# A change to a kernel

A Trainium2 kernel in raw Bass. Each change is traced through the code before it is run; then its result is given, and at the end why.

## The inputs

From the reference program:

~~~python
D_MODEL = 1024
BATCH = 1
SEQ = 256
DEPTH = 1
DA_HEADS = 8
DA_HEAD_DIM = 64
DA_V_DIM = 2 * DA_HEAD_DIM
DA_QK_WIDTH = DA_HEADS * 2 * DA_HEAD_DIM
DA_V_WIDTH = DA_HEADS * DA_V_DIM
DA_Q_BLOCK = 128
SSD_D_INNER = 2 * D_MODEL
SSD_HEAD_DIM = 64
SSD_HEADS = SSD_D_INNER // SSD_HEAD_DIM
SSD_GROUPS = 4
SSD_HEADS_PER_GROUP = SSD_HEADS // SSD_GROUPS
SSD_D_STATE = 128
SSD_BC_WIDTH = SSD_GROUPS * SSD_D_STATE
SSD_XBC_WIDTH = SSD_D_INNER + 2 * SSD_BC_WIDTH
SSD_CONV = 4
SSD_CHUNK = 256
DT_MIN = 0.001
DT_MAX = 0.1
N_BRANCHES = 2
IN_SPLITS = (DA_QK_WIDTH, DA_QK_WIDTH, DA_V_WIDTH, SSD_D_INNER, SSD_XBC_WIDTH, SSD_HEADS, N_BRANCHES * D_MODEL)
IN_WIDTH = sum(IN_SPLITS)
PEER_N_KEYS = 128
PEER_N_EXPERTS = PEER_N_KEYS * PEER_N_KEYS
PEER_HEADS = 8
PEER_TOPK = 16
PEER_QUERY_DIM = 256
PEER_HALF_DIM = PEER_QUERY_DIM // 2
PEER_TOKEN_BLOCK = 512
ALPHA = (2 * DEPTH) ** 0.25
BETA = (8 * DEPTH) ** -0.25
EPS = 1e-5
DEPTH_2 = 2
N_MIXERS = 2
EPS_2 = 1e-6
D_QK = 64
def setup_inputs(seed=0):
    out = dict(first_inputs(seed))
    for name, value in second_inputs(seed + 1).items():
        if name != "x":
            out[name + "_2"] = value
    return out
def setup_inputs(seed=0):
    import zlib
    import numpy as np
    out = dict(_drawn_inputs(seed))
    spreads = {}
    factors = {'b_ada': 3.083,
     'conv_b': 8.0,
     'd_skip': 5.095,
     'ssd_norm_w': 3.871,
     'lambda_q1': 3.062,
     'lambda_k1': 6.973,
     'lambda_q2': 6.687,
     'lambda_k2': 8.0,
     'da_subln_w': 3.752,
     'norm_mix_g_2': 2.744,
     'final_norm_g_2': 2.83,
     'rec_conv_b_2': 3.11,
     'rec_b_a_2': 8.0,
     'rec_b_x_2': 8.0,
     'att_kv_norm_g_2': 8.0}
    for name, (base, spread) in spreads.items():
        noise = np.random.default_rng([zlib.crc32(name.encode()), seed]).standard_normal(out[name].shape)
        drawn = base * np.exp(spread * noise) if base else spread * noise
        out[name] = jnp.asarray(drawn.astype(out[name].dtype))
    for name, factor in factors.items():
        out[name] = (out[name] * factor).astype(out[name].dtype)
    return out
~~~

## The kernel

This version passes the check below. Parts that the changes do not touch are left out, as marked.

~~~python
import math
from contextlib import ExitStack
import concourse.bass as bass
import numpy as np
from concourse import mybir
F32 = mybir.dt.float32
U32 = mybir.dt.uint32
ALU = mybir.AluOpType
ACT = mybir.ActivationFunctionType
AX = mybir.AxisListType
P = 128
TOK = 256
TT = TOK // P
D = 1024
DC = D // P
COLS = 256
SLOTS = 4
TILE = DC * COLS
NEG = -3.0e38
FAR = 1.0e30
HEADS = 8
DA_SCALE = 64 ** -0.5
LAMBDA_INIT = 0.8 - 0.6 * math.exp(0.0)
SSD_HEADS = 32
GROUPS = 4
EPS = 1e-5
EPS_2 = 1e-6
ALPHA = 2.0 ** 0.25
TOPK = 16
EXPERTS = 128 * 128
RG_C = 8.0
H_ATT = 16
H_IDX = 8
ATT_SCALE = 64 ** -0.5
IDX_W_SCALE = (8 ** -0.5) * (64 ** -0.5)
KEEP = 64
BUCKETS = 32
WIDE = P + TOK
STREAM = [("q", 1, 4), ("k", 1, 4), ("v", 1, 4), ("xbc", 1, 12), ("z", 1, 8), ("g", 1, 8),
# ... lines 40 to 43 left out
def _number_tiles():
    tile, colt = 0, 0
    for name, groups, cols in STREAM:
        TILE0[name], COLT0[name] = tile, colt
        tile += groups * cols
        colt += 0 if name == "uk_uv" else cols
    return tile
N_TILES = _number_tiles()
PARAMS = [("b_ada", 48), ("conv_w", 96), ("conv_b", 24), ("ssd_norm_w", 16), ("d_skip", 16), ("subln", 1),
# ... lines 53 to 55 left out
ROWS = [("dt_bias", 32), ("a_log", 32), ("lambda_q1", 64), ("lambda_k1", 64), ("lambda_q2", 64), ("lambda_k2", 64)]
CONSTS = [("ident", P), ("ones", P), ("dist", WIDE), ("triu", TOK), ("iota", TOPK), ("flip", P)]
def offsets(table):
    at, out = 0, {}
    for name, n in table:
        out[name] = (at, at + n)
        at += n
    return out, at
def plan_jobs():
    jobs = ["mod_a"]
    jobs += [("s", 0, 0), ("s", 0, 1)]
    for h in range(HEADS):
        if h == 1:
            jobs.append("dt")
        if h == 4:
            jobs += ["mod_b", "cum0", "cum1"]
        jobs.append(("t", h))
        if h + 1 < HEADS:
            jobs += [("s", h + 1, 0), ("s", h + 1, 1)]
        jobs.append(("o", h))
    jobs += [("yn", h) for h in range(HEADS)]
    jobs += [("xs", i) for i in range(8)] + [("cb", g) for g in range(GROUPS)]
    jobs += [("cr", 0), ("cr", 1)]
    for pair in range(SSD_HEADS // 2):
        if pair + 1 < SSD_HEADS // 2:
            jobs += [("cr", 2 * pair + 2), ("cr", 2 * pair + 3)]
        jobs.append(("y", pair))
    jobs += [("gn", g) for g in range(GROUPS)]
    jobs += ["mean1", "var1"]
    jobs += [("h2", i) for i in range(4)]
    jobs += [("sc", c) for c in range(16)]
    jobs += ["mean2", "var2"]
    jobs += ["rms_mix0"] + [("rg", c) for c in range(8)] + ["rms_mlp0"]
    jobs += ["bv", "rms_mix1", "wi", "rms_c", "ctok"] + [("dot", h) for h in range(H_IDX)]
    jobs += [("ql", h) for h in range(H_ATT)]
    jobs += [("lg", 0), ("lg", 1)]
    for h in range(H_ATT):
        if h + 2 < H_ATT:
            jobs.append(("lg", h + 2))
        jobs += [("pt", h), ("ol", h)]
        if h % 2 == 1:
            jobs.append(("ot", h // 2))
    jobs += ["rms_mlp1", "rms_fin"]
    return {name: n for n, name in enumerate(jobs)}
JOBS = plan_jobs()
def beside_head(h):
    return [("xbc", t) for t in range(3 * h, 3 * h + 3)] if h < 4 else [("z", t) for t in range(2 * h - 8, 2 * h - 6)]
VALUES_BESIDE = [range(0), range(0), range(0), range(0), range(0, 2), range(2, 5), range(5, 8), range(8, 11)]
def program(nc, io):
    PO, NPAR = offsets(PARAMS)
    RO, NROW = offsets(ROWS)
    CO, NCON = offsets(CONSTS)
    ctx = ExitStack()
    with ctx:
        def sb(name, shape, dt=F32):
            return ctx.enter_context(nc.sbuf_tensor(name, shape, dt))
        sems = {}
        def S(name):
            if name not in sems:
                sems[name] = ctx.enter_context(nc.semaphore(name))
            return sems[name]
        ring = sb("ring", [P, SLOTS, TILE])
        X = sb("X", [P, DC, TOK])
        H = sb("H", [P, DC, TOK])
        PROJ = sb("PROJ", [P, 72, TOK])
        V = sb("V", [P, TT, D])
        CONV = sb("CONV", [P, 24, TOK])
        AUX = sb("AUX", [P, 32, TOK])
        SCR = sb("SCR", [P, 3840])
# ... lines 125 to 131 left out
        RS = AUX[:, 31, :]
        PS = ctx.enter_context(nc.psum_tensor("PS", [P, 8, 512], F32))
        def pc(name, i=0, n=1):
            a = PO[name][0] + i
            return par[:, a:a + n]
        def row(name):
            return rows[:, RO[name][0]:RO[name][1]]
        def cst(name, a=0, b=None):
            return con[:, CO[name][0] + a:CO[name][1] if b is None else CO[name][0] + b]
        ident, ones = cst("ident"), cst("ones")
        def flat(ap):
            return ap.rearrange("p a b -> p (a b)")
        def over(ap, n):
            return ap.rearrange("p (o k) -> p o k", o=1).broadcast_to([P, n, ap.shape[1]])
        def each(ap, n):
            return ap.rearrange("p a (b o) -> p a b o", o=1).broadcast_to([P, ap.shape[1], ap.shape[2], n])
        Q, K, Z, XBC, G = (PROJ[:, a:b, :] for a, b in ((0, 8), (8, 16), (16, 32), (32, 56), (56, 72)))
        YA, MIX, YS = PROJ[:, 0:8, :], PROJ[:, 8:16, :], PROJ[:, 32:48, :]
        SC = [[SCR[:, (2 * b + j) * WIDE:(2 * b + j + 1) * WIDE] for j in range(2)] for b in range(2)]
        AM = [SCR[:, (4 + b) * WIDE:(5 + b) * WIDE] for b in range(2)]
        AT = [SCR[:, (6 + b) * WIDE:(7 + b) * WIDE] for b in range(2)]
        AB = [SCR[:, (8 + b) * WIDE:(9 + b) * WIDE] for b in range(2)]
        adaW = AUX[:, :, :].rearrange("p (s k) n -> p s k n", s=SLOTS)
        adaE = PROJ[:, 8:40, :].rearrange("p (s k) n -> p s k n", s=SLOTS)
        def ada_done(i, s):
            return 4 * DC * i + 2 * DC * (s // 2) + 2 * (DC - 1) + s % 2 + 1
        XDT = flat(AUX[:, 0:16, :]).rearrange("p (t n) -> p t n", t=TT)
        CB = flat(AUX[:, 16:22, :]).rearrange("p (g n) -> p g n", g=GROUPS)
        SEG = flat(AUX[:, 22:28, :]).rearrange("p (b n) -> p b n", n=WIDE)
        dt_, dtA, cum, dtx, dty, dtz, arow = (dts[:, i] for i in range(7))
        def bank(job):
            return PS[:, 4 + JOBS[job] % 4, :]
        def wait_made(e, job):
            n = JOBS[job]
            e.wait_ge(S(f"job_made{n % 4}"), n // 4 + 1)
        def made(ins, job):
            ins.then_inc(S(f"job_made{JOBS[job] % 4}"), 1)
        def wait_taken(e, job):
            n = JOBS[job]
            e.wait_ge(S(f"job_taken{n % 4}"), n // 4 + 1)
        def taken(ins, job):
            ins.then_inc(S(f"job_taken{JOBS[job] % 4}"), 1)
        def open_bank(e, job):
            n = JOBS[job]
            if n >= 4:
                e.wait_ge(S(f"job_taken{n % 4}"), n // 4)
            return PS[:, 4 + n % 4, :]
        def colt(name, t):
            return COLT0[name] + t
        def acc(n, c):
            return PS[:, n % 2, c * TOK:(c + 1) * TOK]
        def wait_column(e, name, t, groups=1):
            last = TILE0[name] + t * groups + groups - 1
            e.wait_ge(S(f"tile_used{last % SLOTS}"), last // SLOTS + 1)
        def evacuated(ins, name, t):
            ins.then_inc(S(f"pair_taken{colt(name, t) % 2}"), 1)
        def wait_evacuated(e, name, t):
            n = colt(name, t)
            e.wait_ge(S(f"pair_taken{n % 2}"), 2 * (n // 2 + 1))
# ... lines 191 to 194 left out
            def __init__(self, eng, name):
                self.eng, self.sem, self.n = eng, S(name), 0
            def did(self, ins):
                ins.then_inc(self.sem, 1)
                self.n += 1
            def settle(self):
                self.eng.wait_ge(self.sem, self.n)
        UV = [flat(AUX[:, 8 * i:8 * i + 8, :]) for i in range(4)] + \
             [flat(CONV[:, 8 * i:8 * i + 8, :]) for i in range(3)] + [flat(V[:, :, :])]
        NB = len(UV)
        SPT = HEADS * TOPK
        SLOTS_ALL = TT * SPT
        ND = 4
        H2T = flat(PROJ[:, 0:8, :]).rearrange("p (t n) -> p t n", t=TT)
        QT = PROJ[:, 16:32, :]
        SCO = flat(PROJ[:, 32:48, :]).rearrange("p (t c n) -> p t c n", t=TT, c=16)
        CAND = flat(PROJ[:, 48:64, :]).rearrange("p (t n) -> p t n", t=TT)
        HOT = flat(PROJ[:, 64:66, :]).rearrange("p (j a b) -> p j a b", j=2, a=TOPK)
        TV = SCR[:, 0:512].rearrange("p (t c k) -> p t c k", t=TT, c=16)
        TI = SCR[:, 512:1024].bitcast(U32).rearrange("p (t c k) -> p t c k", t=TT, c=16)
        TIF = SCR[:, 1024:1536].rearrange("p (t c k) -> p t c k", t=TT, c=16)
        TS = SCR[:, 1536:1792].rearrange("p (t h k) -> p t h k", t=TT, h=HEADS)
        TP = SCR[:, 1792:2048].bitcast(U32).rearrange("p (t h k) -> p t h k", t=TT, h=HEADS)
        RANK = SCR[:, 2048:2080].bitcast(U32).rearrange("p (j k) -> p j k", j=2)
        RANKF = SCR[:, 2304:2336].rearrange("p (j k) -> p j k", j=2)
        KEYS = SCR[:, 2816:2848].rearrange("p (j k) -> p j k", j=2)
        EIDX = SCR[:, 3328:3584].bitcast(U32).rearrange("p (t n) -> p t n", t=TT)
        GT = SCR[:, 3584:3840].rearrange("p (t h k) -> p t h k", t=TT, h=HEADS)
        GS_ = small[:, 128:144]
        EPS_COL, EPS2_COL = small[:, 225:226], small[:, 226:227]
        H_GAIN, H_SHIFT, X_GAIN, X_SHIFT = (small[:, a:a + 8] for a in (96, 104, 112, 120))
        DOT = small[:, 176:192]
        GEL = small[:, 192:208]
        W16 = small[:, 208:224]
        PRODS = [flat(PROJ[:, 8 + 4 * i:12 + 4 * i, :]) for i in range(2)]
        DIAG = [PROJ[:, 66 + i // 2, P * (i % 2):P * (i % 2) + P] for i in range(ND)]
        gflat = GT.rearrange("p t h k -> p t (h k)")
        def slot_done(e, n):
            e.wait_ge(S(f"uv_used{n % NB}"), n // NB + 1)
        def y_chunk(t, c):
            return PS[:, (2 if t == 0 else 0) + c // 4, P * (c % 4):P * (c % 4) + P]
        GATE, XR, XCV, RR, II, AA, T1, YR = (PROJ[:, 8 * i:8 * i + 8, :] for i in range(8))
        RGW = flat(CONV[:, 0:16, :]).rearrange("p (g n i m) -> p g n i m", g=2, n=8, i=2)
        HID = PROJ[:, 0:32, :]
        RL = [PROJ[:, 32 + i, :] for i in range(8)]
        SQ2 = PROJ[:, 64:72, :]
        BIAS = flat(CONV[:, :, :]).rearrange("p (h n) -> p h n", h=H_ATT)
        QT2, QI, KI, CR, CN = PROJ[:, 0:8, :], PROJ[:, 8:12, :], PROJ[:, 12, :], PROJ[:, 13, :], PROJ[:, 14, :]
        CTOK = PROJ[:, 15, :].rearrange("p (t c) -> p t c", t=TT)
        QLAT = PROJ[:, 16:32, :]
        w8 = flat(PROJ[:, 32:56, :]).rearrange("p (n k) -> p n k", k=WIDE)
        SCW, TMP, TMP2, MSK = w8[:, 0, :], w8[:, 1, :], w8[:, 2, :], w8[:, 3, :]
        PR = [w8[:, 4 + i, :] for i in range(4)]
        PT = [w8[:, 8 + i, :] for i in range(2)]
        OL = [w8[:, 10 + i, 0:TOK] for i in range(4)]
        OT = PROJ[:, 56:64, :]
        WI = small[:, 0:16].rearrange("p (t h) -> p t h", t=TT)
        BVS = AUX[0:16, 0:2, :].rearrange("p a b -> p (a b)")
        WWI = flat(AUX[:, 2:4, :])[:, 0:64].rearrange("p (k h) -> p k h", k=DC)
        SELH = flat(AUX[:, 4:6, :])[0:BUCKETS, 0:WIDE]
        RELB = flat(AUX[:, 6:8, :])[0:BUCKETS, 0:H_ATT]
        SK = PROJ[:, 70, :].rearrange("p (j k) -> p j k", j=2)
        RGC = small[:, 16:32]
        MX, SM = small[:, 32:64], small[:, 64:96]
        def SQA(h):
            return PROJ[:, 8 + h, :]
        ukuv = ring[:, (TILE0["uk_uv"]) % SLOTS, :]
        UK = ukuv[:, 0:1024].rearrange("p (g c) -> p g c", g=8)
        UVV = ukuv[:, 1024:2048].rearrange("p (h v) -> p h v", h=H_ATT)
# ... lines 264 to 266 left out
            def load(i, s):
                sp.dma_start(ring[:, s, :], io["stream"][SLOTS * i + s]).then_inc(S(f"tile_landed{s}"), 16)
# ... lines 269 to 283 left out
        def _(pe):
            def tile_wait(name, i):
                t = TILE0[name] + i
                pe.wait_ge(S(f"tile_landed{t % SLOTS}"), 16 * (t // SLOTS + 1))
                return ring[:, t % SLOTS, :].rearrange("p (k n) -> p k n", k=DC)
            def tile_done(ins, name, i):
                ins.then_inc(S(f"tile_used{(TILE0[name] + i) % SLOTS}"), 1)
            def project(name, t, src, groups=1, ready=None):
                n = colt(name, t)
                if n >= 2:
                    pe.wait_ge(S(f"pair_taken{n % 2}"), 2 * (n // 2))
                for g in range(groups):
                    w = tile_wait(name, t * groups + g)
                    for c in range(2):
                        for k in range(DC):
                            if ready and c == 0:
                                ready(g * DC + k)
                            mm = pe.matmul(acc(n, c), w[:, k, c * P:(c + 1) * P], src[:, g * DC + k, :],
                                           start=(g == 0 and k == 0 and (c == 0 or groups == 1)),
                                           stop=(g == groups - 1 and k == DC - 1), skip_group_check=groups > 1)
                    tile_done(mm, name, t * groups + g)
            def h_from(i):
                return lambda k: pe.wait_ge(S("h_ready"), i * DC + k + 1)
            def taken_from(name):
                def ready(k):
                    n = colt(name, k // 2)
                    pe.wait_ge(S(f"pair_taken{n % 2}"), 2 * (n // 2) + k % 2 + 1)
                return ready
            def sum_chunks(job, src, n, width=TOK, ready=None):
                o = open_bank(pe, job)
                for k in range(n):
                    if ready:
                        ready(k)
                    mm = pe.matmul(o[:, 0:width], ones, src[:, k, :], start=(k == 0), stop=(k == n - 1))
                made(mm, job)
# ... lines 319 to 338 left out
            def scores(h):
                for j in range(2):
                    o = open_bank(pe, ("s", h, j))
                    q, k = Q[64 * j:64 * j + 64, h, :], K[64 * j:64 * j + 64, h, :]
                    pe.matmul(o[:, 0:P], q[:, 0:P], k[:, 0:P], start=True, stop=True)
                    mm = pe.matmul(o[:, P:WIDE], q[:, P:TOK], k[:, :], start=True, stop=True)
                    made(mm, ("s", h, j))
            def attend_transpose(h):
                o = open_bank(pe, ("t", h))
                pe.wait_ge(S("da_diff"), h + 1)
                a = AM[h % 2]
                pe.transpose(o[:, 0:P], a[:, 0:P], ident)
                pe.transpose(o[:, P:2 * P], a[:, P:2 * P], ident)
                made(pe.transpose(o[:, 2 * P:3 * P], a[:, 2 * P:3 * P], ident), ("t", h))
            def attend(h):
                o = open_bank(pe, ("o", h))
                wait_taken(pe, ("t", h))
                at = AT[h % 2]
                pe.matmul(o[:, 0:TOK], V[:, 0, h * P:(h + 1) * P], at[:, 0:TOK], start=True, stop=False)
                made(pe.matmul(o[:, P:TOK], V[:, 1, h * P:(h + 1) * P], at[:, TOK:WIDE], start=False, stop=True), ("o", h))
# ... lines 359 to 406 left out
            for g in range(GROUPS):
# ... lines 408 to 410 left out
                made(pe.matmul(o[:, TOK:WIDE], b[:, P:TOK], c[:, P:TOK], start=True, stop=True), ("cb", g))
            def cum_row(h):
                o = open_bank(pe, ("cr", h))
                pe.matmul(o[:, 0:TOK], dtA[:, 0, h:h + 1].broadcast_to([P, P]), cst("triu"), start=True, stop=False)
                made(pe.matmul(o[:, P:TOK], dtA[:, 1, h:h + 1].broadcast_to([P, P]), cst("triu", 0, P),
                               start=False, stop=True), ("cr", h))
            cum_row(0)
            cum_row(1)
            project("g", 2, H)
            for pair in range(SSD_HEADS // 2):
                if pair in (2, 4, 6, 8, 10):
                    project("g", 2 + pair // 2, H)
                if pair + 1 < SSD_HEADS // 2:
                    cum_row(2 * pair + 2)
                    cum_row(2 * pair + 3)
                o = open_bank(pe, ("y", pair))
                if pair == 0:
                    for i in (4, 5, 6, 7):
                        wait_taken(pe, ("xs", i))
                for e in range(2):
                    h = 2 * pair + e
                    pe.wait_ge(S("ssd_w"), h + 1)
                    w = SEG[:, h % 4, :]
                    y = o[64 * e:64 * e + 64, :]
                    pe.matmul(y[:, 0:TOK], XDT[:, 0, 64 * h:64 * h + 64], w[:, 0:TOK], start=True, stop=False)
                    mm = pe.matmul(y[:, P:TOK], XDT[:, 1, 64 * h:64 * h + 64], w[:, TOK:WIDE], start=False, stop=True)
                made(mm, ("y", pair))
            pe.wait_ge(S("ya_ready"), 1)
            for t in range(4):
# ... lines 440 to 449 left out
            def key_scores(t):
                if t == 0:
                    pe.wait_ge(S("sk_landed"), 16)
                wait_evacuated(pe, "query", t)
                for c in (2 * t, 2 * t + 1):
                    o = open_bank(pe, ("sc", c))
                    for u in range(TT):
                        mm = pe.matmul(o[:, u * P:(u + 1) * P], QT[:, c, u * P:(u + 1) * P], SK[:, c % 2, :],
                                       start=True, stop=True)
                    made(mm, ("sc", c))
            def weigh_value(n):
                t, k, b = n // SPT, n % SPT, n % NB
                pe.wait_ge(S("diag_ready"), n + 1)
                for c in range(DC):
                    mm = pe.matmul(y_chunk(t, c), UV[b][:, D + c * P:D + (c + 1) * P], DIAG[n % ND],
                                   start=(k == 0 and c % 4 == 0), stop=(k == SPT - 1), skip_group_check=True)
                mm.then_inc(S(f"uv_used{b}"), 1)
            for t in range(8):
# ... lines 468 to 484 left out
            def rms(job, k):
                sum_chunks(job, SQ2, DC, ready=lambda c: pe.wait_ge(S("rms_square"), DC * (k - 1) + c + 1))
            rms("rms_mix0", 1)
            def gate_products(c0):
                pe.wait_ge(S("xcv_sum"), c0 + 4)
                for c in range(c0, c0 + 4):
                    o = open_bank(pe, ("rg", c))
                    n, oc = c // 2, c % 2
                    for g in range(2):
                        for k in range(2):
                            mm = pe.matmul(o[:, g * TOK:(g + 1) * TOK], RGW[:, g, 2 * n + k, oc, :], XCV[:, 2 * n + k, :],
                                           start=(k == 0), stop=(k == 1))
                    made(mm, ("rg", c))
# ... lines 498 to 581 left out
            def logits(h):
                o = open_bank(pe, ("lg", h))
                if h == 0:
                    pe.wait_ge(S("bias_landed"), 32)
                    for i in range(12, 16):
                        wait_taken(pe, ("ql", i))
                pe.matmul(o[:, 0:WIDE], cst("flip"), BIAS[:, h, :], start=True, stop=False)
                pe.matmul(o[:, 0:P], QLAT[:, h, 0:P], CN[:, 0:P], start=False, stop=False)
                made(pe.matmul(o[:, P:WIDE], QLAT[:, h, P:TOK], CN, start=False, stop=True), ("lg", h))
# ... lines 591 to 644 left out
        def _(act):
            st = Steps(act, "act_step")
            def on(*a, **k):
                st.did(act.activation(*a, **k))
            act.dma_start(rows[:, :], io["rows"]).then_inc(S("rows_landed"), 16)
            for s in range(SLOTS):
                act.dma_start(flat(adaW[:, s]), io["ada"][s]).then_inc(S(f"ada_landed{s}"), 16)
            for s in range(SLOTS):
                act.dma_start(flat(adaE[:, s]), io["ada"][SLOTS + s]).then_inc(S(f"ada_early{s}"), 16)
            act.dma_start(wdt[:, :, :], io["wdt"]).then_inc(S("wdt_landed"), 16)
            act.wait_ge(S("params_landed"), 32)
            act.activation(small[:, 240:248], pc("c", 0, 8), ACT.Silu).then_inc(S("c_ready"), 1)
            def ada_load(i):
                for s in range(SLOTS):
                    act.wait_ge(S("ada_tiles"), ada_done(i - 1 if i > 2 else 0, s))
                    act.dma_start(flat(adaW[:, s]), io["ada"][4 * i + s]).then_inc(S(f"ada_landed{s}"), 16)
            ada_load(2)
            act.wait_ge(S("h_ready"), DC)
            act.activation(X[:, :, :], X[:, :, :], ACT.Copy, scale=ALPHA).then_inc(S("x_scaled"), 1)
            act.wait_ge(S("lam_dots"), 2)
            act.activation(small[:, 18:20], small[:, 16:18], ACT.Exp).then_inc(S("lam_exp"), 1)
            def copy_out(name, t, dst):
                n = colt(name, t)
                wait_column(act, name, t)
                for c in range(2):
                    evacuated(act.activation(dst(c), acc(n, c), ACT.Copy), name, t)
# ... lines 671 to 676 left out
            def da_exp(h):
                act.wait_ge(S("da_negmax"), h + 1)
                for j in range(2):
                    for t in range(TT):
                        k = 2 * j + t
                        s = SC[h % 2][j][:, 0:P] if t == 0 else SC[h % 2][j][:, P:WIDE]
                        act.activation(s, s, ACT.Exp, bias=small[:, 8 * (h % 2) + k:8 * (h % 2) + k + 1],
                                       accum_out=small[:, 8 * (h % 2) + 4 + k:8 * (h % 2) + 5 + k]).then_inc(S("da_exp"), 1)
            dest = {"xbc": XBC, "z": Z, "g": G}
            def g_out(t):
                copy_out("g", t, lambda c: G[:, 2 * t + c, :])
            for h in range(HEADS):
# ... lines 689 to 693 left out
                wait_made(act, ("t", h))
                taken(act.activation(AT[h % 2], bank(("t", h))[:, 0:WIDE], ACT.Copy), ("t", h))
                wait_made(act, ("o", h))
                taken(act.activation(YA[:, h, :], bank(("o", h))[:, 0:TOK], ACT.Copy), ("o", h))
                if h == 2:
                    act.wait_ge(S("rows_landed"), 16)
                    on(arow[:, 0, :], row("a_log"), ACT.Exp)
                    act.wait_ge(S("dt_negabs"), 1)
                    on(flat(dty), flat(dtx), ACT.Exp)
                    st.settle()
                    act.activation(flat(dtz), flat(dty), ACT.Ln, bias=1.0).then_inc(S("dt_ln"), 1)
            for h in range(HEADS):
                if h == 0:
                    wait_taken(act, ("o", 7))
                    wait_taken(act, ("o", 6))
                    g_out(0)
                act.activation(SQA(h), YA[:, h, :], ACT.Square).then_inc(S("da_square"), 1)
            for c in range(24):
                act.wait_ge(S("conv_sum"), c + 1)
                act.activation(CONV[:, c, :], CONV[:, c, :], ACT.Silu).then_inc(S("conv_ready"), 1)
            g_out(1)
            act.activation(Z[:, :, :], Z[:, :, :], ACT.Silu).then_inc(S("z_ready"), 1)
            act.wait_ge(S("da_var"), 1)
            act.activation(MIX[:, :, :], MIX[:, :, :], ACT.Sqrt).then_inc(S("da_rstd"), 1)
            g_out(2)
            for h in range(SSD_HEADS):
                if h % 4 == 0 and 4 <= h <= 20:
                    g_out(2 + h // 4)
                wait_taken(act, ("cr", h))
                act.activation(SEG[:, h % 4, :], SEG[:, h % 4, :], ACT.Exp).then_inc(S("decay_ready"), 1)
            for c in range(0, 16, 8):
                act.activation(G[:, c:c + 8, :], G[:, c:c + 8, :], ACT.Sigmoid).then_inc(S("g_ready"), 1)
            for c in range(16):
                act.wait_ge(S("ys_gated"), c + 1)
                act.activation(CONV[:, c, :], YS[:, c, :], ACT.Square).then_inc(S("ys_square"), 1)
            act.wait_ge(S("eps_set"), 1)
            for g in range(GROUPS):
                wait_made(act, ("gn", g))
                taken(act.activation(AUX[:, 28 + g, :], bank(("gn", g))[:, 0:TOK], ACT.Sqrt, scale=1.0 / 512, bias=EPS_COL), ("gn", g))
            def norm_help(k):
                for c in range(DC):
                    if c < DC - 1:
                        act.wait_ge(S("centered"), (DC - 1) * (k - 1) + c + 1)
                    else:
                        wait_taken(act, f"mean{k}")
                    act.activation(PROJ[:, 48 + c, :], H[:, c, :], ACT.Square).then_inc(S("ln_square"), 1)
                wait_made(act, f"var{k}")
                taken(act.activation(RS[:, :], bank(f"var{k}")[:, 0:TOK], ACT.Sqrt, scale=1.0 / D, bias=EPS_COL), f"var{k}")
            norm_help(1)
            act.dma_start(PROJ[:, 70, :], io["sk"]).then_inc(S("sk_landed"), 16)
            for c in range(DC):
                act.wait_ge(S("h_ready"), DC + c + 1)
                act.activation(X[:, c, :], X[:, c, :], ACT.Identity, scale=X_GAIN[:, c:c + 1], bias=X_SHIFT[:, c:c + 1])\
                    .then_inc(S("x_scaled"), 1)
            def score_out(t):
                for c in (2 * t, 2 * t + 1):
                    wait_made(act, ("sc", c))
                    taken(act.activation(SCO[:, :, c, :], bank(("sc", c))[:, 0:TOK].rearrange("p (t n) -> p t n", t=TT),
                                         ACT.Copy), ("sc", c))
            def gate_exp(j):
                t, h = j // HEADS, j % HEADS
                act.wait_ge(S("top_shifted"), j + 1)
                act.activation(GT[:, t, h, :], GT[:, t, h, :], ACT.Exp, accum_out=GS_[:, j:j + 1]).then_inc(S("top_exp"), 1)
            def gelu(n):
                act.wait_ge(S("dot_ready"), n + 1)
                act.activation(GEL[:, n % 16:n % 16 + 1], DOT[:, n % 16:n % 16 + 1], ACT.Gelu).then_inc(S("gelu_ready"), 1)
            def weight(n):
                t, k, col = n // SPT, n % SPT, n % 16
                act.wait_ge(S("gates_ready"), n // TOPK + 1)
                act.wait_ge(S("gelu_ready"), n + 1)
                act.activation(W16[:, col:col + 1], GEL[:, col:col + 1], ACT.Copy, scale=gflat[:, t, k:k + 1])\
                    .then_inc(S("weight_ready"), 1)
                if n >= ND:
                    slot_done(act, n - ND)
                act.wait_ge(S("weight_ready"), n + 1)
                act.activation(DIAG[n % ND], ident, ACT.Copy, scale=W16[:, col:col + 1]).then_inc(S("diag_ready"), 1)
            for t in range(8):
                copy_out("query", t, lambda c: QT[:, 2 * t + c, :])
# ... lines 772 to 790 left out
            for b in range(NB):
                act.wait_ge(S(f"uv_used{b}"), SLOTS_ALL // NB)
            act.dma_start(flat(CONV[:, 0:16, :]), io["rgw"]).then_inc(S("rgw_landed"), 16)
            act.dma_start(WWI[:, :, :], io["wwi"]).then_inc(S("bias_consts_landed"), 16)
            act.dma_start(SELH, io["selh"]).then_inc(S("bias_consts_landed"), 16)
            act.dma_start(RELB, io["relb"]).then_inc(S("bias_consts_landed"), 16)
            norm_help(2)
            def rms_help(job, last=None):
                for c in range(DC):
                    if last:
                        n = colt(last, c // 2)
                        act.wait_ge(S(f"pair_taken{n % 2}"), 2 * (n // 2) + c % 2 + 1)
                    else:
                        act.wait_ge(S("x_ready"), c + 1)
                    act.activation(SQ2[:, c, :], X[:, c, :], ACT.Square).then_inc(S("rms_square"), 1)
                wait_made(act, job)
                taken(act.activation(RS[:, :], bank(job)[:, 0:TOK], ACT.Sqrt, scale=1.0 / D, bias=EPS2_COL), job)
            act.wait_ge(S("lam_negabs"), 1)
            on(RGC[:, 8:16], RGC[:, 0:8], ACT.Exp)
            st.settle()
            act.activation(RGC[:, 0:8], RGC[:, 8:16], ACT.Ln, bias=1.0).then_inc(S("lam_ln"), 1)
            rms_help("rms_mix0")
            def rec_gate_out(t):
                n = colt("rec_in", t)
                wait_column(act, "rec_in", t)
                for c in range(2):
                    evacuated(act.activation(GATE[:, 2 * (t - 4) + c, :], acc(n, c), ACT.Gelu_apprx_tanh), "rec_in", t)
            def sigmoids(c0):
                for c in range(c0, c0 + 4):
                    wait_made(act, ("rg", c))
                    b = bank(("rg", c))
                    on(RR[:, c, :], b[:, 0:TOK], ACT.Sigmoid, bias=pc("rec_b_a", c))
                    taken(act.activation(II[:, c, :], b[:, TOK:2 * TOK], ACT.Sigmoid, bias=pc("rec_b_x", c)), ("rg", c))
# ... lines 824 to 834 left out
            for c in (0, 4):
                act.wait_ge(S("u_square"), c // 4 + 1)
                act.activation(T1[:, c:c + 4, :], T1[:, c:c + 4, :], ACT.Sqrt, scale=-1.0).then_inc(S("u_root"), 1)
            rec_gate_out(7)
            rms_help("rms_mlp0", "rec_out")
            def mlp(layer):
                up = f"up{layer}"
                n0, t0 = COLT0[up], TILE0[up]
                with act.Fori(0, 4) as i:
                    for s in range(4):
                        act.wait_ge(S(f"tile_used{(t0 + s) % SLOTS}"), (t0 + s) // SLOTS + 1 + i)
                        for c in range(2):
                            act.wait_ge(S("hidden"), 32 * layer + 1 + i * 8)
                            act.activation(RL[2 * s + c], acc(n0 + s, c), ACT.Relu)\
                                .then_inc(S(f"pair_taken{(n0 + s) % 2}"), 1)
# ... lines 850 to 860 left out
            def att_q_out(t):
                copy_out("att_in", t, lambda c: QT2[:, 2 * (t - 3) + c, :])
# ... lines 863 to 877 left out
            def att_exp(h):
                act.wait_ge(S("lg_negmax"), h + 1)
                for t in range(TT):
                    p = PR[h % 4][:, 0:P] if t == 0 else PR[h % 4][:, P:WIDE]
                    k = 2 * (h % 4) + t
                    act.activation(p, p, ACT.Exp, bias=MX[:, k:k + 1], accum_out=SM[:, k:k + 1]).then_inc(S("lg_exp"), 1)
            att_exp(0)
            for h in range(H_ATT):
# ... lines 886 to 898 left out
        def _(dve):
# ... lines 900 to 990 left out
            for h in range(HEADS):
                da_scores(h)
                if h == 0:
                    dve.wait_ge(S("lam_exp"), 1)
                    did(dve.scalar_tensor_tensor(small[:, 20:21], small[:, 19:20], -LAMBDA_INIT, small[:, 18:19],
                                                 ALU.add, ALU.subtract))
                    settle()
                if h == 1:
                    dve.wait_ge(S("rows_landed"), 16)
                    wait_made(dve, "dt")
                    taken(dve.tensor_tensor(dt_[:, :, :], bank("dt")[:, 0:64].rearrange("p (t n) -> p t n", t=TT),
                                            over(row("dt_bias"), TT), ALU.add), "dt")
                    wait_taken(dve, "dt")
                    dve.scalar_tensor_tensor(flat(dtx), flat(dt_), -1.0, flat(dt_), ALU.mult, ALU.min).then_inc(S("dt_negabs"), 1)
                if h < 4:
                    ada(2 + h, 4 * h)
                da_combine(h)
                if h == 3:
                    dve.wait_ge(S("dt_ln"), 1)
                    did(dve.scalar_tensor_tensor(flat(dt_), flat(dt_), 0.0, flat(dtz), ALU.max, ALU.add))
                    settle()
                    dve.scalar_tensor_tensor(dtA[:, :, :], dt_[:, :, :], -1.0, over(arow[:, 0, :], TT), ALU.mult, ALU.mult)\
                        .then_inc(S("dta_ready"), 1)
                if h == 4:
                    wait_made(dve, "mod_b")
                    taken(dve.tensor_tensor(mod[:, 16:48], bank("mod_b")[:, 0:32], pc("b_ada", 16, 32), ALU.add), "mod_b")
                    wait_taken(dve, "mod_b")
                    did(dve.tensor_scalar(mod[:, 32:40], mod[:, 32:40], 1.0, None, ALU.add))
# ... lines 1019 to 1022 left out
                    did(dve.tensor_scalar(X_GAIN, g, ALPHA, None, ALU.mult))
                    did(dve.tensor_scalar(X_SHIFT, b, ALPHA, None, ALU.mult))
                    settle()
                    did(dve.tensor_tensor(H_SHIFT, H_SHIFT, mod[:, 24:32], ALU.add))
                    for t in range(TT):
                        wait_made(dve, f"cum{t}")
                        taken(dve.tensor_copy(cum[:, t, :], bank(f"cum{t}")[:, 0:32]), f"cum{t}")
                        wait_taken(dve, f"cum{t}")
                if 4 <= h < 7:
                    for t in range(4 * (h - 4), 4 * (h - 4) + 4):
                        wait_evacuated(dve, "xbc", t)
                    conv(8 * (h - 4), 8, XBC, "conv_w", "conv_b", 24, CONV, "conv_sum")
            for h in range(HEADS):
                wait_made(dve, ("yn", h))
                taken(dve.tensor_scalar(MIX[:, h, :], bank(("yn", h))[:, 0:TOK], 1.0 / P, EPS, ALU.mult, ALU.add), ("yn", h))
            for h in range(4, 8):
                wait_taken(dve, ("yn", h))
            dve.reciprocal(MIX[:, :, :], MIX[:, :, :]).then_inc(S("da_var"), 1)
            did(dve.tensor_scalar(small[:, 21:22], pc("subln"), 1.0 - LAMBDA_INIT, None, ALU.mult))
            for i in range(8):
                wait_made(dve, ("xs", i))
                t, q = i % 2, i // 2
                taken(dve.tensor_tensor(XDT[:, t, 512 * q:512 * q + 512].rearrange("p (h n) -> p h n", n=64),
                                        bank(("xs", i)).rearrange("p (h n) -> p h n", n=64),
                                        dt_[:, t, 8 * q:8 * q + 8].rearrange("p (h o) -> p h o", o=1).broadcast_to([P, 8, 64]),
                                        ALU.mult), ("xs", i))
            for g in range(GROUPS):
                wait_made(dve, ("cb", g))
                b = bank(("cb", g))
                did(dve.tensor_tensor(CB[:, g, 0:TOK], b[:, 0:TOK], cst("triu"), ALU.mult))
                taken(dve.tensor_tensor(CB[:, g, TOK:WIDE], b[:, TOK:WIDE], cst("triu", 0, P), ALU.mult), ("cb", g))
            settle()
            for g in range(GROUPS):
                wait_taken(dve, ("cb", g))
            dve.wait_ge(S("da_rstd"), 1)
            dve.scalar_tensor_tensor(YA[:, :, :], YA[:, :, :], small[:, 21:22], MIX[:, :, :], ALU.mult, ALU.mult)\
                .then_inc(S("ya_ready"), 1)
            def segment(h):
                wait_made(dve, ("cr", h))
                b = bank(("cr", h))
                if h >= 4:
                    wait_made(dve, ("y", (h - 4) // 2))
                did(dve.tensor_scalar(SEG[:, h % 4, 0:TOK], b[:, 0:TOK], cum[:, 0, h:h + 1], 0.0, ALU.subtract, ALU.min))
                taken(dve.tensor_scalar(SEG[:, h % 4, TOK:WIDE], b[:, P:TOK], cum[:, 1, h:h + 1], 0.0,
                                        ALU.subtract, ALU.min), ("cr", h))
            def weigh(h):
                dve.wait_ge(S("decay_ready"), h + 1)
                dve.tensor_tensor(SEG[:, h % 4, :], SEG[:, h % 4, :], CB[:, h // 8, :], ALU.mult).then_inc(S("ssd_w"), 1)
            def gate_out(pair):
                wait_made(dve, ("y", pair))
                taken(dve.scalar_tensor_tensor(YS[:, pair, :], CONV[:, pair, :], pc("d_skip", pair), bank(("y", pair))[:, 0:TOK],
                                               ALU.mult, ALU.add), ("y", pair))
                wait_taken(dve, ("y", pair))
                if pair == 0:
                    dve.wait_ge(S("z_ready"), 1)
                dve.tensor_tensor(YS[:, pair, :], YS[:, pair, :], Z[:, pair, :], ALU.mult).then_inc(S("ys_gated"), 1)
            segment(0)
            segment(1)
            for pair in range(SSD_HEADS // 2):
                if pair >= 1:
                    gate_out(pair - 1)
                if pair + 1 < SSD_HEADS // 2:
                    segment(2 * pair + 2)
                weigh(2 * pair)
                if pair + 1 < SSD_HEADS // 2:
                    segment(2 * pair + 3)
                weigh(2 * pair + 1)
            gate_out(SSD_HEADS // 2 - 1)
            dve.wait_ge(S("g_ready"), 2)
            for t in range(4):
                n = colt("attn", t)
                wait_column(dve, "attn", t)
                for c in range(2):
                    k = 2 * t + c
                    evacuated(dve.tensor_tensor(MIX[:, k, :], acc(n, c), G[:, k, :], ALU.mult), "attn", t)
            for g in range(GROUPS):
                wait_taken(dve, ("gn", g))
                did(dve.reciprocal(AUX[:, 28 + g, :], AUX[:, 28 + g, :]))
                settle()
                for k in range(4 * g, 4 * g + 4):
                    dve.scalar_tensor_tensor(YS[:, k, :], YS[:, k, :], pc("ssd_norm_w", k), AUX[:, 28 + g, :], ALU.mult, ALU.mult)\
                        .then_inc(S("ys_ready"), 1)
                dve.wait_ge(S("ys_ready"), 4 * (g + 1))
# ... lines 1106 to 1123 left out
            def center(i):
                wait_made(dve, f"mean{i}")
                for c in range(DC):
                    ins = dve.scalar_tensor_tensor(H[:, c, :], bank(f"mean{i}")[:, 0:TOK], -1.0 / D, X[:, c, :], ALU.mult, ALU.add)
                    if c < DC - 1:
                        ins.then_inc(S("centered"), 1)
                    else:
                        taken(ins, f"mean{i}")
                wait_taken(dve, f"mean{i}")
                wait_taken(dve, f"var{i}")
                did(dve.reciprocal(RS[:, :], RS[:, :]))
                settle()
# ... lines 1136 to 1145 left out
            def top16(rows_, vals, idx):
                for half in (0, 8):
                    for r, v in zip(rows_, vals):
                        did(dve.max(v[:, half:half + 8], r))
                    settle()
                    for r, v, x in zip(rows_, vals, idx):
                        did(dve.max_index(x[:, half:half + 8], v[:, half:half + 8], r))
                    settle()
                    if half == 0:
                        for r, v in zip(rows_, vals):
                            did(dve.match_replace(r, v[:, 0:8], r, NEG))
                        settle()
            def pick_keys(j):
                t, h = j // HEADS, j % HEADS
                cs = (2 * h, 2 * h + 1)
                for c in cs:
                    wait_taken(dve, ("sc", c))
                top16([SCO[:, t, c, :] for c in cs], [TV[:, t, c, :] for c in cs], [TI[:, t, c, :] for c in cs])
                did(dve.tensor_copy(TIF[:, t, 2 * h:2 * h + 2, :], TI[:, t, 2 * h:2 * h + 2, :]))
            def pick_pairs(j):
                t, h = j // HEADS, j % HEADS
                cand = CAND[:, t, 256 * h:256 * h + 256]
                did(dve.tensor_tensor(cand.rearrange("p (a b) -> p a b", a=TOPK),
                                      TV[:, t, 2 * h, :].rearrange("p (k o) -> p k o", o=1).broadcast_to([P, TOPK, TOPK]),
                                      over(TV[:, t, 2 * h + 1, :], TOPK), ALU.add))
                settle()
                top16([cand], [TS[:, t, h, :]], [TP[:, t, h, :]])
                dve.tensor_scalar(GT[:, t, h, :], TS[:, t, h, :], TS[:, t, h, 0:1], None, ALU.subtract)\
                    .then_inc(S("top_shifted"), 1)
# ... lines 1175 to 1193 left out
            def gates(j):
                t, h = j // HEADS, j % HEADS
                dve.wait_ge(S("top_exp"), j + 1)
                did(dve.reciprocal(GS_[:, j:j + 1], GS_[:, j:j + 1]))
                settle()
                dve.tensor_scalar(GT[:, t, h, :], GT[:, t, h, :], GS_[:, j:j + 1], None, ALU.mult).then_inc(S("gates_ready"), 1)
            def dot(n):
                b = n % NB
                dve.wait_ge(S(f"uv_landed{b}"), 16 * (n // NB + 1))
                if n >= 2:
                    dve.wait_ge(S("dot_ready"), n - 1)
                dve.tensor_tensor_reduce(PRODS[n % 2], UV[b][:, 0:D], H2T[:, n // SPT, :], 1.0, 0.0, ALU.mult, ALU.add,
                                         DOT[:, n % 16:n % 16 + 1]).then_inc(S("dot_ready"), 1)
            def add_ffn(t):
                slot_done(dve, (t + 1) * SPT - 1)
                for c in range(DC):
                    x = X[:, c, t * P:(t + 1) * P]
                    dve.scalar_tensor_tensor(x, y_chunk(t, c), mod[:, 40 + c:41 + c], x, ALU.mult, ALU.add)\
                        .then_inc(S("y_added"), 1)
# ... lines 1213 to 1247 left out
            def rms_norm(job, g, g0, out_sem="h_ready"):
                wait_taken(dve, job)
                did(dve.reciprocal(RS[:, :], RS[:, :]))
                settle()
                for c in range(DC):
                    dve.scalar_tensor_tensor(H[:, c, :], X[:, c, :], pc(g, g0 + c), RS[:, :], ALU.mult, ALU.mult)\
                        .then_inc(S(out_sem), 1)
            dve.scalar_tensor_tensor(RGC[:, 0:8], pc("rec_lambda", 0, 8), -1.0, pc("rec_lambda", 0, 8), ALU.mult, ALU.min).then_inc(S("lam_negabs"), 1)
            did(dve.tensor_scalar(small[:, 232:240], pc("rec_lambda", 0, 8), 0.0, None, ALU.min))
            dve.wait_ge(S("lam_ln"), 1)
# ... lines 1258 to 1288 left out
            def residual(name):
                for t in range(4):
                    n = colt(name, t)
                    wait_column(dve, name, t)
                    for c in range(2):
                        k = 2 * t + c
                        evacuated(dve.tensor_tensor(X[:, k, :], acc(n, c), X[:, k, :], ALU.add), name, t)
                wait_evacuated(dve, name, 2)
                wait_evacuated(dve, name, 3)
# ... lines 1298 to 1363 left out
            def logit(h):
                wait_made(dve, ("lg", h))
                p = PR[h % 4]
                if h >= 4:
                    wait_made(dve, ("pt", h - 4))
                b = bank(("lg", h))
                m = MX[:, 2 * (h % 4):2 * (h % 4) + 2]
                did(dve.tensor_tensor_reduce(p[:, 0:P], b[:, 0:P], MSK[:, 0:P], 1.0, NEG, ALU.add, ALU.max, m[:, 0:1]))
                taken(dve.tensor_tensor_reduce(p[:, P:WIDE], b[:, P:WIDE], MSK[:, P:WIDE], 1.0, NEG, ALU.add, ALU.max,
                                               m[:, 1:2]), ("lg", h))
                wait_taken(dve, ("lg", h))
                dve.tensor_scalar(m, m, -1.0, None, ALU.mult).then_inc(S("lg_negmax"), 1)
# ... lines 1376 to 1391 left out
def lay_out(np_, inputs):
    a = {k: np_.asarray(v) for k, v in inputs.items()}
    def tiles(w):
        i, o = w.shape
        return w.reshape(i // D, DC, P, o // COLS, COLS).transpose(3, 0, 2, 1, 4).reshape(-1, P, TILE)
    def cols(v):
        return v.reshape(-1, P).T
# ... lines 1399 to 1412 left out
    def dist(q0, n):
        d = (q0 + p_[:, None] - np_.arange(n)[None, :]).astype(f)
        return np_.where(d >= 0, d, f(FAR)).astype(f)
    con = np_.concatenate([np_.eye(P, dtype=f), np_.ones((P, P), f), dist(0, P), dist(P, TOK),
                           (p_[:, None] <= m_[None, :]).astype(f), np_.tile(np_.arange(TOPK, dtype=f), (P, 1)),
# ... lines 1418 to 1427 left out
    return {
# ... lines 1429 to 1431 left out
        "rows": np_.tile(rows, (P, 1)),
# ... lines 1433 to 1442 left out
def kernel(**inputs):
# ... lines 1444 to 1449 left out
    for name, a in lay_out(_np, inputs).items():
        a = _np.ascontiguousarray(a)
        arrays[f"in_{name}_dram"] = a
        io[name] = nc.dram_tensor(f"in_{name}_dram", a.shape, _mybir.dt.from_np(a.dtype), kind="ExternalInput").ap()
    io["bv"] = nc.dram_tensor("bias_by_distance", (H_ATT, WIDE), F32, kind="Internal").ap()
    io["outT"] = nc.dram_tensor("out_0_dram", (P, DC, TOK), F32, kind="ExternalOutput").ap()
# ... lines 1456 to 1460 left out
~~~

## The check

Each version is built for the chip and then run in the instruction-level simulator with its race detector on. The run must end, and the outputs must be finite and agree with the reference within bounds. A version can fail by a data race, a semaphore race, a deadlock, NaN or inf, wrong values, a read of memory that it has not written, or a refusal by the build. The simulator fills memory that was never written with NaN and refuses most reads of bytes that still belong to an earlier tile. The race detector takes semaphore waits and drains, with what follows from them, as order. Queue order serves between TensorE's matmuls and transposes, except in the row-tile case below; on another engine it does not order a compute instruction's write after an earlier compute instruction's read, whatever the distance. It also counts as data races, when nothing orders them, two engines on one PSUM bank and 32-partition quadrant, reads included; two matmuls from different row tiles of one tiling mode into one bank and quadrant; and two Pool instructions in which different Q7 cores both read or both write the same 16 partitions, the cores being counted from each operand's start partition. A wait on an engine's compute instruction covers its earlier compute instructions. Most reads of SBUF or PSUM bytes last written under another tensor's name are refused, padding included.

## Change 1, to the kernel above

~~~diff
--- before.py
+++ after.py
@@ -75,10 +75,10 @@
         jobs.append(("o", h))
     jobs += [("yn", h) for h in range(HEADS)]
     jobs += [("xs", i) for i in range(8)] + [("cb", g) for g in range(GROUPS)]
-    jobs += [("cr", 0), ("cr", 1)]
+    jobs += [("cr", h) for h in range(4)]
     for pair in range(SSD_HEADS // 2):
-        if pair + 1 < SSD_HEADS // 2:
-            jobs += [("cr", 2 * pair + 2), ("cr", 2 * pair + 3)]
+        if pair + 2 < SSD_HEADS // 2:
+            jobs += [("cr", 2 * pair + 4), ("cr", 2 * pair + 5)]
         jobs.append(("y", pair))
     jobs += [("gn", g) for g in range(GROUPS)]
     jobs += ["mean1", "var1"]
@@ -153,11 +153,12 @@
         AB = [SCR[:, (8 + b) * WIDE:(9 + b) * WIDE] for b in range(2)]
         adaW = AUX[:, :, :].rearrange("p (s k) n -> p s k n", s=SLOTS)
         adaE = PROJ[:, 8:40, :].rearrange("p (s k) n -> p s k n", s=SLOTS)
+        NSEG = 6
         def ada_done(i, s):
             return 4 * DC * i + 2 * DC * (s // 2) + 2 * (DC - 1) + s % 2 + 1
         XDT = flat(AUX[:, 0:16, :]).rearrange("p (t n) -> p t n", t=TT)
         CB = flat(AUX[:, 16:22, :]).rearrange("p (g n) -> p g n", g=GROUPS)
-        SEG = flat(AUX[:, 22:28, :]).rearrange("p (b n) -> p b n", n=WIDE)
+        SEG = flat(AUX[:, 22:31, :]).rearrange("p (b n) -> p b n", n=WIDE)
         dt_, dtA, cum, dtx, dty, dtz, arow = (dts[:, i] for i in range(7))
         def bank(job):
             return PS[:, 4 + JOBS[job] % 4, :]
@@ -414,15 +415,15 @@
                 pe.matmul(o[:, 0:TOK], dtA[:, 0, h:h + 1].broadcast_to([P, P]), cst("triu"), start=True, stop=False)
                 made(pe.matmul(o[:, P:TOK], dtA[:, 1, h:h + 1].broadcast_to([P, P]), cst("triu", 0, P),
                                start=False, stop=True), ("cr", h))
-            cum_row(0)
-            cum_row(1)
+            for h in range(4):
+                cum_row(h)
             project("g", 2, H)
             for pair in range(SSD_HEADS // 2):
+                if pair + 2 < SSD_HEADS // 2:
+                    cum_row(2 * pair + 4)
+                    cum_row(2 * pair + 5)
                 if pair in (2, 4, 6, 8, 10):
                     project("g", 2 + pair // 2, H)
-                if pair + 1 < SSD_HEADS // 2:
-                    cum_row(2 * pair + 2)
-                    cum_row(2 * pair + 3)
                 o = open_bank(pe, ("y", pair))
                 if pair == 0:
                     for i in (4, 5, 6, 7):
@@ -430,7 +431,7 @@
                 for e in range(2):
                     h = 2 * pair + e
                     pe.wait_ge(S("ssd_w"), h + 1)
-                    w = SEG[:, h % 4, :]
+                    w = SEG[:, h % NSEG, :]
                     y = o[64 * e:64 * e + 64, :]
                     pe.matmul(y[:, 0:TOK], XDT[:, 0, 64 * h:64 * h + 64], w[:, 0:TOK], start=True, stop=False)
                     mm = pe.matmul(y[:, P:TOK], XDT[:, 1, 64 * h:64 * h + 64], w[:, TOK:WIDE], start=False, stop=True)
@@ -716,11 +717,17 @@
             act.wait_ge(S("da_var"), 1)
             act.activation(MIX[:, :, :], MIX[:, :, :], ACT.Sqrt).then_inc(S("da_rstd"), 1)
             g_out(2)
+            for t in range(TT):
+                wait_taken(act, f"cum{t}")
             for h in range(SSD_HEADS):
                 if h % 4 == 0 and 4 <= h <= 20:
                     g_out(2 + h // 4)
-                wait_taken(act, ("cr", h))
-                act.activation(SEG[:, h % 4, :], SEG[:, h % 4, :], ACT.Exp).then_inc(S("decay_ready"), 1)
+                wait_made(act, ("cr", h))
+                if h >= NSEG:
+                    wait_made(act, ("y", (h - NSEG) // 2))
+                b = bank(("cr", h))
+                on(SEG[:, h % NSEG, 0:TOK], b[:, 0:TOK], ACT.Exp, bias=cum[:, 0, h:h + 1])
+                taken(act.activation(SEG[:, h % NSEG, TOK:WIDE], b[:, P:TOK], ACT.Exp, bias=cum[:, 1, h:h + 1]), ("cr", h))
             for c in range(0, 16, 8):
                 act.activation(G[:, c:c + 8, :], G[:, c:c + 8, :], ACT.Sigmoid).then_inc(S("g_ready"), 1)
             for c in range(16):
@@ -1026,8 +1033,7 @@
                     did(dve.tensor_tensor(H_SHIFT, H_SHIFT, mod[:, 24:32], ALU.add))
                     for t in range(TT):
                         wait_made(dve, f"cum{t}")
-                        taken(dve.tensor_copy(cum[:, t, :], bank(f"cum{t}")[:, 0:32]), f"cum{t}")
-                        wait_taken(dve, f"cum{t}")
+                        taken(dve.tensor_scalar(cum[:, t, :], bank(f"cum{t}")[:, 0:32], -1.0, None, ALU.mult), f"cum{t}")
                 if 4 <= h < 7:
                     for t in range(4 * (h - 4), 4 * (h - 4) + 4):
                         wait_evacuated(dve, "xbc", t)
@@ -1057,17 +1063,10 @@
             dve.wait_ge(S("da_rstd"), 1)
             dve.scalar_tensor_tensor(YA[:, :, :], YA[:, :, :], small[:, 21:22], MIX[:, :, :], ALU.mult, ALU.mult)\
                 .then_inc(S("ya_ready"), 1)
-            def segment(h):
-                wait_made(dve, ("cr", h))
-                b = bank(("cr", h))
-                if h >= 4:
-                    wait_made(dve, ("y", (h - 4) // 2))
-                did(dve.tensor_scalar(SEG[:, h % 4, 0:TOK], b[:, 0:TOK], cum[:, 0, h:h + 1], 0.0, ALU.subtract, ALU.min))
-                taken(dve.tensor_scalar(SEG[:, h % 4, TOK:WIDE], b[:, P:TOK], cum[:, 1, h:h + 1], 0.0,
-                                        ALU.subtract, ALU.min), ("cr", h))
             def weigh(h):
-                dve.wait_ge(S("decay_ready"), h + 1)
-                dve.tensor_tensor(SEG[:, h % 4, :], SEG[:, h % 4, :], CB[:, h // 8, :], ALU.mult).then_inc(S("ssd_w"), 1)
+                wait_taken(dve, ("cr", h))
+                dve.scalar_tensor_tensor(SEG[:, h % NSEG, :], SEG[:, h % NSEG, :], 1.0, CB[:, h // 8, :], ALU.min, ALU.mult)\
+                    .then_inc(S("ssd_w"), 1)
             def gate_out(pair):
                 wait_made(dve, ("y", pair))
                 taken(dve.scalar_tensor_tensor(YS[:, pair, :], CONV[:, pair, :], pc("d_skip", pair), bank(("y", pair))[:, 0:TOK],
@@ -1076,17 +1075,12 @@
                 if pair == 0:
                     dve.wait_ge(S("z_ready"), 1)
                 dve.tensor_tensor(YS[:, pair, :], YS[:, pair, :], Z[:, pair, :], ALU.mult).then_inc(S("ys_gated"), 1)
-            segment(0)
-            segment(1)
             for pair in range(SSD_HEADS // 2):
-                if pair >= 1:
-                    gate_out(pair - 1)
-                if pair + 1 < SSD_HEADS // 2:
-                    segment(2 * pair + 2)
                 weigh(2 * pair)
-                if pair + 1 < SSD_HEADS // 2:
-                    segment(2 * pair + 3)
                 weigh(2 * pair + 1)
+                if pair >= 2:
+                    gate_out(pair - 2)
+            gate_out(SSD_HEADS // 2 - 2)
             gate_out(SSD_HEADS // 2 - 1)
             dve.wait_ge(S("g_ready"), 2)
             for t in range(4):
~~~

### Trace

1. The hunks in order.
 - Job plan: `cr` 0 to 3 are listed first, then `cr` 2p+4 and 2p+5 before `y` p. This renumbers banks 4 to 7 and `job_made*`/`job_taken*`.
 - `NSEG = 6`, and SEG grows from AUX rows 22:28 to 22:31.
 - PE: four `cum_row` calls come first. In the pair loop `cum_row(2p+4)` and `cum_row(2p+5)` now stand before `project("g", ...)`. The weights are read at `h % NSEG`.
 - ScalarE: it waits for both `cum` jobs, then does Exp straight from PSUM with bias `cum` and signals `cr` taken. `decay_ready` is gone.
 - VectorE: `cum` is stored negated, and its per-t wait is dropped.
 - VectorE: `segment` is removed; `weigh` waits for `cr` taken and does min 1.0, then times CB.
 - VectorE loop: weigh 2p, weigh 2p+1, then `gate_out(p-2)`, with two more `gate_out` calls after the loop.

2. Job numbers. Let b = JOBS[("cr", 0)]. Then cr0 to cr3 are b to b+3, cr4 = b+4, cr5 = b+5, y0 = b+6, cr6 = b+7, cr7 = b+8, y1 = b+9, cr8 = b+10, cr9 = b+11, y2 = b+12. In general cr(2p+4) = b+3p+4 and y(p) = b+3p+6. The last are cr30 = b+43, cr31 = b+44, y13 = b+45, y14 = b+46, y15 = b+47, gn0 = b+48. PE opens banks in that same order, so plan and issue order agree.

3. SEG storage. Rows 22:31 hold 9 × 256 = 2304 columns, which is 6 × 384, so the view divides. CB ends at row 22 and RS is row 31, so there is no overlap with either. Rows 28 to 30 become the `gn` results only after `wait_made(act, ("gn", g))`, which PE reaches after y15. Before that, adaW covered these rows. The body of `ada` is left out; its printed calls stand at heads 0 to 3 on VectorE, before the `cum` evacuation at head 4 that ScalarE waits for. No overlap failure appears here.

4. Is `cum` ready and of the right sign? VectorE writes `-cum` with `taken(dve.tensor_scalar(... -1.0, None, ALU.mult), f"cum{t}")`, and ScalarE executes `wait_taken(act, f"cum{t}")` for t = 0 and 1. The Trainium skill gives ACTIVATE as func(scale × in + bias), with a [128,1] bias allowed, so Exp(row − cum) is the former subtraction. ScalarE may read PSUM. Clamping after Exp at 1.0 equals clamping the exponent at 0 wherever Exp is finite. Where row − cum is large and positive, Exp may reach inf before `ALU.min` restores 1.0. The sizes of `a_log` and dt are not printed, so this remains a possibility only.

5. SEG reuse. Head 6 uses slot 0 again. ScalarE waits for `("y", 0)` made, and y0 holds the matmuls of heads 0 and 1, the readers of slots 0 and 1. Head 31 uses slot 1 and waits for y12, which read heads 24 and 25; 25 % 6 = 1. `weigh` waits for `cr` taken, whose increment is on the second Exp and covers the first. The removed `decay_ready` wait is therefore replaced.

6. Bank waits without regard to `g`. `open_bank` for job n requires `job_taken{n%4}` at n//4, meaning every earlier job of that residue has been taken. cr4 needs cr0, cr5 needs cr1, y0 needs cr2, cr6 needs cr3, cr7 needs cr4, y1 needs cr5, and cr8 (b+10) needs y0 (b+6). For a middle pair p, cr(2p+4) needs job b+3p = y(p−2), taken by `gate_out(p-2)` after weigh(2p+1). Head 2p+1's Exp needs `cr` 2p+1, issued two pairs earlier, and y(p−3). At the end y14 needs y12, y15 needs cr30, gn0 needs cr31, and gn1 needs y13. Taken alone, these close without a cycle.

7. Does the moved `project("g", ...)` still agree with ScalarE's order? ScalarE runs `if h % 4 == 0 and 4 <= h <= 20: g_out(2 + h // 4)` before the Exp of that head. At h = 4 this is `g_out(3)`, whose `copy_out` does `wait_column(act, "g", 3)`. Tiles are numbered q 0–3, k 4–7, v 8–11, xbc 12–23, z 24–31, g 32–39, so g3 is tile 35. The wait is `tile_used3 >= 9`. Tile 31 brings that semaphore to 8, and only `project("g", 3)` brings the ninth increment.

8. Where PE issues `project("g", 3)`. It is at pair 2, since 2 + 2//2 = 3, and the new order is `cum_row(8)`, `cum_row(9)`, then the project. `cum_row(8)` begins with `open_bank(pe, ("cr", 8))`, which by step 6 waits until y0 is taken.

9. Who takes y0. Only `gate_out(0)` does. The VectorE loop runs weigh 0, 1 at pair 0; weigh 2, 3 at pair 1; and at pair 2 weigh 4, weigh 5, then `if pair >= 2: gate_out(pair - 2)`. So `gate_out(0)` follows `weigh(4)`, which starts with `wait_taken(dve, ("cr", 4))`.

10. Who takes cr4. Only ScalarE at h = 4 does, with its second Exp. In the program that Exp stands after `g_out(3)`. The chain is:
 - ScalarE h = 4 waits for tile 35 used;
 - PE reaches tile 35 only after `cum_row(8)`;
 - `cum_row(8)` waits for y0 taken;
 - VectorE takes y0 only after `weigh(4)`;
 - `weigh(4)` waits for cr4 taken, which is ScalarE h = 4.
 The chain closes on itself.

11. Can an increment from elsewhere free one of them? `job_taken{(b+6)%4}` is shared by cr2 (b+2), y0 and cr8; cr2 counts one short of what cr8 needs, and later jobs of that residue lie behind cr8 on PE. `job_taken{b%4}` is shared by cr0, cr4 and cr7 + 0 offsets that differ. This last item needs correcting: cr7 is b+8, which is the same residue as b and b+4, and ScalarE takes it at h = 7, after h = 4. So it cannot serve `weigh(4)` either. The only later g tile in slot 3 is tile 39, which is g7 and lies at PE pair 10. No wait is met early.

12. Did the old order have this cycle? The project stood before the pair's `cum_row` calls, and `gate_out(pair - 1)` stood before the pair's weighs, so neither the y0 edge nor the weigh edge lay in front of g3. The change made both edges at once: `cum_row` ahead of the project, and `gate_out` two pairs late.

13. Do the earlier trips reach this state? Heads 0 to 3 pass: cr0 to cr3 are issued before the loop, and ScalarE takes them after `g_out(2)`, which PE issues before the loop. PE completes y0 and y1, since ssd_w reaches 4 and cr6, cr7 and y1 need cr3, cr4 and cr5. Correction: cr7 (b+8) needs cr4 (b+4) taken, so PE already stops in pair 1 at `cum_row(7)`, and cr4 in turn waits on `g_out(3)`, which lies later on PE. This is an even shorter cycle of PE and ScalarE alone: cr7 waits for cr4, cr4 follows g3 on ScalarE, and g3 follows cr7 on PE.

14. Weighing. The cycle of step 13 depends only on program order and semaphore counts, so it holds on every schedule. The inf possibility of step 4 rests on unprinted value ranges and on heads 0 to 3 only. The storage, bias and reuse checks closed. The forecast is a hang, with PE at `cum_row(7)`, ScalarE at `g_out(3)` and VectorE at `weigh(4)`.

Verdict before the run: it deadlocks (chance of passing: 3 in 100).

### Result

The version deadlocked.

~~~text
DeadlockException: Deadlock detected!
simulate(): machine quiescent with 22 timeline(s) still parked — deadlock:
  core 0 I-1054: parked on SemWait { wait: SyncWait { sync_type: semaphore, id: 107, ant_name: Some("job_taken1"), wait_mode: sem_ge_imm, wait_value: Some(16), wait_reg: None }, receive_overhead_ns: 29 }
  core 0 I-10604: parked on SemWait { wait: SyncWait { sync_type: semaphore, id: 107, ant_name: Some("job_taken1"), wait_mode: sem_ge_imm, wait_value: Some(16), wait_reg: None }, receive_overhead_ns: 7 }
  core 0 I-13269: parked on SemWait { wait: SyncWait { sync_type: semaphore, id: 113, ant_name: Some("tile_used3"), wait_mode: sem_ge_reg, wait_value: None, wait_reg: Some("SP_SP___fori_60_i_snap_63") }, receive_overhead_ns: 0 }
  core 0 I-5693: parked on SemWait { wait: SyncWait { sync_type: semaphore, id: 157, ant_name: Some("experts_ready"), wait_mode: sem_ge_imm, wait_value: Some(1), wait_reg: None }, receive_overhead_ns: 8 }
  core 0 I-7032: parked on SemWait { wait: SyncWait { sync_type: semaphore, id: 113, ant_name: Some("tile_used3"), wait_mode: sem_ge_imm, wait_value: Some(9), wait_reg: None }, receive_overhead_ns: 8 }
[cut]
~~~

## Trying a fix

Step 13 found this. With cr0 as job 57, both `job_taken1` waits for 16 await cr4, job 61: `cum_row(7)` and `weigh(4)`. ScalarE's `tile_used3` wait for 9 is g3. Each `g_out` must follow the Exps that PE's advanced `cum_row` calls need; this keeps PE's new order.

~~~diff
--- before.py
+++ after.py
@@ -721,6 +721,6 @@
                 wait_taken(act, f"cum{t}")
             for h in range(SSD_HEADS):
-                if h % 4 == 0 and 4 <= h <= 20:
-                    g_out(2 + h // 4)
+                if h % 4 == 0 and 8 <= h <= 24:
+                    g_out(1 + h // 4)
                 wait_made(act, ("cr", h))
                 if h >= NSEG:
~~~

Before the g project of pair p, PE needs cr(2p+2) and y(p-2) taken, which rest on Exps up to 2p+2. ScalarE now evacuates that column after Exp 2p+3, so the cycle opens for g3 to g7. The later g7 is still ordered before Sigmoid through y12, which follows cr25. An inf from Exp is cut to 1.0 by `ALU.min`. Left-out users of AUX rows 28 to 30 remain the main risk. Chance of passing: 87 in 100.

The patched version produced NaN or inf.

~~~text
NonfiniteError: dt.float32@PS_set+3584:[[4096, 128], [1, 256]]_acted has 57 nonfinite elements, 0.1739501953125%
~~~

### A second try, on top of the first

The run shows the first try's cause was right: the deadlock is gone, and the possibility of step 4 now shows. Offset 3584 is 7 × 512, so the operand is bank 7 of `PS`, columns 0 to 255: the input of the first Exp. Its result holds 57 nonfinite elements of 128 × 256. For a masked position before the key, row − cum is positive, because `dtA` is negative, and a large value overflows. The check refuses that result at the instruction, before `ALU.min` in `weigh`. The change moved the clamp behind Exp. A repair has to clamp first. ScalarE can do it without restoring `segment`: Relu(cum − row), then Exp with scale −1.0, gives exp(min(row − cum, 0)). That needs `cum` unnegated and a settle between the two passes.

~~~diff
--- before.py
+++ after.py
@@ -727,6 +727,8 @@
                     wait_made(act, ("y", (h - NSEG) // 2))
                 b = bank(("cr", h))
-                on(SEG[:, h % NSEG, 0:TOK], b[:, 0:TOK], ACT.Exp, bias=cum[:, 0, h:h + 1])
-                taken(act.activation(SEG[:, h % NSEG, TOK:WIDE], b[:, P:TOK], ACT.Exp, bias=cum[:, 1, h:h + 1]), ("cr", h))
+                on(SEG[:, h % NSEG, 0:TOK], b[:, 0:TOK], ACT.Relu, scale=-1.0, bias=cum[:, 0, h:h + 1])
+                on(SEG[:, h % NSEG, TOK:WIDE], b[:, P:TOK], ACT.Relu, scale=-1.0, bias=cum[:, 1, h:h + 1])
+                st.settle()
+                taken(act.activation(SEG[:, h % NSEG, :], SEG[:, h % NSEG, :], ACT.Exp, scale=-1.0), ("cr", h))
             for c in range(0, 16, 8):
                 act.activation(G[:, c:c + 8, :], G[:, c:c + 8, :], ACT.Sigmoid).then_inc(S("g_ready"), 1)
@@ -1034,5 +1036,5 @@
                     for t in range(TT):
                         wait_made(dve, f"cum{t}")
-                        taken(dve.tensor_scalar(cum[:, t, :], bank(f"cum{t}")[:, 0:32], -1.0, None, ALU.mult), f"cum{t}")
+                        taken(dve.tensor_copy(cum[:, t, :], bank(f"cum{t}")[:, 0:32]), f"cum{t}")
                 if 4 <= h < 7:
                     for t in range(4 * (h - 4), 4 * (h - 4) + 4):
~~~

Exp now sees only values at or below zero, so its result lies between 0 and 1 and `ALU.min` changes nothing. `st.settle()` counts both Relus, which orders the in-place Exp, and the `cr` increment on Exp still covers the bank reads for PE and the slot for `weigh`. Job counts and the `g_out` places are unchanged, so no new cycle arises. The risk left is a fault later in the program, which neither run is shown to have reached. Chance of passing: 89 in 100.

The patched version passed the check.

The last run confirms both patches together (the patched version was not run on a chip); the second patch was not run without the first. Together they remove both faults that the check reported. By step 4's reckoning, `ALU.min` would have turned the inf into 1.0, so the second patch may leave the values that reach the output unchanged; what it surely removes is the nonfinite result that the check refuses.

The second message names no head, and bank 7 fits cr2, taken before `g_out(3)`, as well as cr8, taken after it. In the first run `weigh(4)` was already waiting, so heads 0 to 3 had passed their Exps without such a report, which points to cr8 or later. The pass settles for the whole program that the deadlock is gone.

Given up: earlier evacuation of g3 to g7, and each `cr` bank is held until Exp ends, although after the second patch only the two Relus read it. By the same counts, projecting g3 to g7 before odd pairs' `cum_row` calls would also break the cycle.

## Why change 1 failed

The rule, from the code: `open_bank` waits for the job four earlier, and each engine runs its own waits in order. In the kernel before change 1, cr6 and cr7 followed `project("g", 3)` in pair 2, so ScalarE could evacuate g3 and go on to head 4.

The second fault has its own rule, which the run shows for Exp: the check refuses an activation's nonfinite result where the activation makes it, even if a later clamp would hide it. Before change 1, `segment` applied `ALU.min` with 0.0 ahead of Exp, which protected these lines.

A chip would hang on the first fault too: the Trainium skill's hang page names unsatisfiable semaphore waits as a cause.

The trace in hindsight. Step 13 decided the deadlock.

False: step 13, "PE completes y0 and y1"; PE completes y0 but not y1, which follows `cum_row(7)`. The same step corrects this. The chain of steps 8 to 10 through `cum_row(8)` is a true dependency, but PE never gets that far.

Step 4's doubt came true: after the first try the check reported nonfinite elements at the Exp from bank 7. That the clamp would restore 1.0 did not help, as the check stops at the instruction. The patched version clamps with Relu first. Step 3 rested partly on the left-out `ada`.

To carry over. When a producer's issue order is moved ahead of another of its jobs, list for each bank reuse which engine must first take the older job, and check that this engine does not first wait for the job now issued later. When a clamp is moved behind Exp, check also that Exp stays finite without it.
